# Rescheduling the per-group attention phase: Pool rotation placement, the buffer for the GLA output squares, and the vector engine's order of maxima and weights

A Trainium2 kernel in raw Bass, reviewed for correctness before it was run.

## The reference

~~~python
import math
import jax, jax.numpy as jnp
from jax import lax
import numpy as np
D_MODEL = 1024
BATCH = 1
SEQ = 512
DEPTH = 2
ROPE_THETA = 10000.0
NORM_EPS = 1e-6
BRANCH_W = D_MODEL // 2
N_BRANCH = 3
GLA_HEADS = 4
GLA_DV = BRANCH_W // GLA_HEADS
GLA_DK = GLA_DV // 2
GLA_RANK = 16
GLA_TAU = 16.0
GLA_CHUNK = 64
GLA_QK_W = GLA_HEADS * GLA_DK
DIFF_HEADS = 4
DIFF_D = BRANCH_W // (2 * DIFF_HEADS)
DIFF_QK_W = DIFF_HEADS * 2 * DIFF_D
DIFF_QBLOCK = 128
DIL_HEADS = 8
DIL_HD = BRANCH_W // DIL_HEADS
DIL_W = DIL_HEADS * DIL_HD
DIL_PATTERNS = ((128, 1), (512, 4), (2048, 16))
DIL_QBLOCK = 64
IN_SPLITS = (
    GLA_QK_W, GLA_QK_W, BRANCH_W, BRANCH_W, GLA_RANK, GLA_RANK,
    DIFF_QK_W, DIFF_QK_W, BRANCH_W, BRANCH_W,
    DIL_W, DIL_W, BRANCH_W, BRANCH_W,
    N_BRANCH * D_MODEL,
)
IN_COLS = sum(IN_SPLITS)
kernel_name = "hybrid_gla_diff_dilated_encoder"
def rms_norm(x, g):
    xf = x.astype(jnp.float32)
    y = xf * lax.rsqrt(jnp.mean(xf * xf, axis=-1, keepdims=True) + NORM_EPS)
    return (y * g.astype(jnp.float32)).astype(x.dtype)
def rope_tables(seq, dim):
    inv = 1.0 / (ROPE_THETA ** (jnp.arange(0, dim, 2, dtype=jnp.float32) / dim))
    ang = jnp.arange(seq, dtype=jnp.float32)[:, None] * inv[None, :]
    return jnp.cos(ang), jnp.sin(ang)
def apply_rope(x, cos, sin):
    x1, x2 = jnp.split(x.astype(jnp.float32), 2, axis=-1)
    return jnp.concatenate([x1 * cos - x2 * sin, x2 * cos + x1 * sin], axis=-1).astype(x.dtype)
def split_points():
    pts, acc = [], 0
    for s in IN_SPLITS[:-1]:
        acc += s
        pts.append(acc)
    return pts
def gla_one_direction(q, k, v, log_a):
    B, H, S, DK = q.shape
    DV = v.shape[-1]
    C = GLA_CHUNK
    N = S // C
    q = q.reshape(B, H, N, C, DK)
    k = k.reshape(B, H, N, C, DK)
    v = v.reshape(B, H, N, C, DV)
    b = jnp.cumsum(log_a.reshape(B, H, N, C, DK), axis=3)
    b_last = b[:, :, :, -1:, :]
    q_hat = q * jnp.exp(b)
    k_hat = k * jnp.exp(-b)
    tri = jnp.tril(jnp.ones((C, C), dtype=bool))
    att = jnp.where(tri, jnp.einsum('bhncd,bhnjd->bhncj', q_hat, k_hat), 0.0)
    o_intra = jnp.einsum('bhncj,bhnje->bhnce', att, v)
    k_end = k * jnp.exp(b_last - b)
    upd = jnp.einsum('bhncd,bhnce->nbhde', k_end, v)
    decay = jnp.moveaxis(jnp.exp(b_last[:, :, :, 0, :]), 2, 0)[..., None]
    def step(state, inp):
        d, u = inp
        return d * state + u, state
    _, s_in = lax.scan(step, jnp.zeros((B, H, DK, DV), q.dtype), (decay, upd))
    o_inter = jnp.einsum('bhncd,nbhde->bhnce', q_hat, s_in)
    return (o_intra + o_inter).reshape(B, H, S, DV)
def diff_attention(q, k, v, lam):
    B, H, _, S, d = q.shape
    nb = S // DIFF_QBLOCK
    qb = jnp.moveaxis(q.reshape(B, H, 2, nb, DIFF_QBLOCK, d), 3, 0)
    scale = d ** -0.5
    def block(qblk):
        s = jnp.einsum('bhtqd,bhtkd->bhtqk', qblk, k, preferred_element_type=jnp.float32) * scale
        p = jax.nn.softmax(s, axis=-1)
        w = p[:, :, 0] - lam * p[:, :, 1]
        return jnp.einsum('bhqk,bhke->bhqe', w.astype(v.dtype), v)
    o = lax.map(block, qb)
    return jnp.moveaxis(o, 0, 2).reshape(B, H, S, 2 * d)
def dilated_window_attention(q, k, v, dilation, half):
    B, H, S, hd = q.shape
    Sr = S // dilation
    bq = math.gcd(DIL_QBLOCK, Sr)
    nb = Sr // bq
    L = bq + 2 * half
    def to_classes(t):
        return t.reshape(B, H, Sr, dilation, hd).transpose(0, 1, 3, 2, 4)
    qc, kc, vc = to_classes(q), to_classes(k), to_classes(v)
    pad = ((0, 0), (0, 0), (0, 0), (half, half), (0, 0))
    kp = jnp.pad(kc, pad)
    vp = jnp.pad(vc, pad)
    idx = (jnp.arange(nb) * bq)[:, None] + jnp.arange(L)[None, :]
    kb = kp[:, :, :, idx, :]
    vb = vp[:, :, :, idx, :]
    qb = qc.reshape(B, H, dilation, nb, bq, hd)
    s = jnp.einsum('bhrnqd,bhrnld->bhrnql', qb, kb, preferred_element_type=jnp.float32) * (hd ** -0.5)
    rel = jnp.arange(L)[None, :] - half - jnp.arange(bq)[:, None]
    src = idx[:, None, :] - half
    valid = (jnp.abs(rel) <= half)[None] & (src >= 0) & (src < Sr)
    s = jnp.where(valid, s, -1e30)
    lse = jax.nn.logsumexp(s, axis=-1)
    p = jnp.exp(s - lse[..., None])
    o = jnp.einsum('bhrnql,bhrnld->bhrnqd', p.astype(v.dtype), vb)
    o = o.reshape(B, H, dilation, Sr, hd).transpose(0, 1, 3, 2, 4).reshape(B, H, S, hd)
    lse = lse.reshape(B, H, dilation, Sr).transpose(0, 1, 3, 2).reshape(B, H, S)
    return o, lse
def hybrid_layer(x, layer, cos_b, sin_b, cos_c, sin_c, norm_g, w_in, gla_gate_up, gla_gate_b,
                 gla_norm_g, diff_lambda, diff_norm_g, w_branch, w_out):
    B, S, _ = x.shape
    f32 = jnp.float32
    h = rms_norm(x, norm_g)
    proj = jnp.einsum('bsd,dc->bsc', h, w_in)
    (a_q, a_k, a_v, a_g, a_lf, a_lb,
     b_q, b_k, b_v, b_g,
     c_q, c_k, c_v, c_g, merge) = jnp.split(proj, split_points(), axis=-1)
    def heads(t, n):
        return t.reshape(B, S, n, -1).transpose(0, 2, 1, 3)
    qa = heads(a_q, GLA_HEADS).astype(f32) * (GLA_DK ** -0.5)
    ka = heads(a_k, GLA_HEADS).astype(f32)
    va = heads(a_v, GLA_HEADS).astype(f32)
    la_f = heads(jax.nn.log_sigmoid((a_lf @ gla_gate_up[0] + gla_gate_b[0]).astype(f32)) / GLA_TAU, GLA_HEADS)
    la_b = heads(jax.nn.log_sigmoid((a_lb @ gla_gate_up[1] + gla_gate_b[1]).astype(f32)) / GLA_TAU, GLA_HEADS)
    flip = lambda t: jnp.flip(t, axis=2)
    o_a = gla_one_direction(qa, ka, va, la_f) + flip(gla_one_direction(flip(qa), flip(ka), flip(va), flip(la_b)))
    o_a = rms_norm(o_a.transpose(0, 2, 1, 3), gla_norm_g).reshape(B, S, BRANCH_W).astype(x.dtype)
    y_a = o_a * jax.nn.silu(a_g)
    qb = apply_rope(b_q.reshape(B, S, DIFF_HEADS, 2, DIFF_D).transpose(0, 2, 3, 1, 4), cos_b, sin_b)
    kb = apply_rope(b_k.reshape(B, S, DIFF_HEADS, 2, DIFF_D).transpose(0, 2, 3, 1, 4), cos_b, sin_b)
    vb = heads(b_v, DIFF_HEADS)
    lam_init = 0.8 - 0.6 * math.exp(-0.3 * layer)
    dl = diff_lambda.astype(f32)
    lam = jnp.exp(jnp.sum(dl[0] * dl[1])) - jnp.exp(jnp.sum(dl[2] * dl[3])) + lam_init
    o_b = diff_attention(qb, kb, vb, lam)
    o_b = rms_norm(o_b.transpose(0, 2, 1, 3), diff_norm_g) * (1.0 - lam_init)
    y_b = o_b.reshape(B, S, BRANCH_W).astype(x.dtype) * jax.nn.silu(b_g)
    qc = apply_rope(heads(c_q, DIL_HEADS), cos_c, sin_c)
    kc = apply_rope(heads(c_k, DIL_HEADS), cos_c, sin_c)
    vc = heads(c_v, DIL_HEADS)
    outs, lses = [], []
    for window, dil in DIL_PATTERNS:
        o_g, lse_g = dilated_window_attention(qc, kc, vc, dil, window // (2 * dil))
        outs.append(o_g)
        lses.append(lse_g)
    wts = jax.nn.softmax(jnp.stack(lses, axis=0), axis=0)
    o_c = jnp.einsum('gbhs,gbhsd->bhsd', wts, jnp.stack(outs, axis=0).astype(f32))
    y_c = o_c.transpose(0, 2, 1, 3).reshape(B, S, BRANCH_W).astype(x.dtype) * jax.nn.silu(c_g)
    y = jnp.stack([y_a, y_b, y_c], axis=2)
    z = jnp.einsum('bsgw,gwd->bsgd', y, w_branch)
    gates = jax.nn.sigmoid(merge.reshape(B, S, N_BRANCH, D_MODEL))
    mixed = jnp.sum(gates * z, axis=2)
    return x + jnp.einsum('bsd,de->bse', mixed, w_out)
def setup_inputs(seed: int = 0) -> dict:
    key = jax.random.key(seed)
    ks = jax.random.split(key, 12)
    nrm = jax.random.normal
    return {
        "x": nrm(ks[0], (BATCH, SEQ, D_MODEL), jnp.float32),
        "norm_g": 1.0 + 0.02 * nrm(ks[1], (DEPTH, D_MODEL), jnp.float32),
        "w_in": nrm(ks[2], (DEPTH, D_MODEL, IN_COLS), jnp.float32) * D_MODEL ** -0.5,
        "gla_gate_up": nrm(ks[3], (DEPTH, 2, GLA_RANK, GLA_QK_W), jnp.float32) * GLA_RANK ** -0.5,
        "gla_gate_b": 0.02 * nrm(ks[4], (DEPTH, 2, GLA_QK_W), jnp.float32),
        "gla_norm_g": 1.0 + 0.02 * nrm(ks[5], (DEPTH, GLA_DV), jnp.float32),
        "diff_lambda": 0.1 * nrm(ks[6], (DEPTH, 4, DIFF_D), jnp.float32),
        "diff_norm_g": 1.0 + 0.02 * nrm(ks[7], (DEPTH, 2 * DIFF_D), jnp.float32),
        "w_branch": nrm(ks[8], (DEPTH, N_BRANCH, BRANCH_W, D_MODEL), jnp.float32) * BRANCH_W ** -0.5,
        "w_out": nrm(ks[9], (DEPTH, D_MODEL, D_MODEL), jnp.float32) * D_MODEL ** -0.5,
        "final_norm_g": 1.0 + 0.02 * nrm(ks[10], (D_MODEL,), jnp.float32),
    }
def reference(x, norm_g, w_in, gla_gate_up, gla_gate_b, gla_norm_g, diff_lambda, diff_norm_g,
              w_branch, w_out, final_norm_g):
    S = x.shape[1]
    cos_b, sin_b = rope_tables(S, DIFF_D)
    cos_c, sin_c = rope_tables(S, DIL_HD)
    for layer in range(DEPTH):
        x = hybrid_layer(x, layer, cos_b, sin_b, cos_c, sin_c, norm_g[layer], w_in[layer],
                         gla_gate_up[layer], gla_gate_b[layer], gla_norm_g[layer],
                         diff_lambda[layer], diff_norm_g[layer], w_branch[layer], w_out[layer])
    return rms_norm(x, final_norm_g)
_drawn_inputs = setup_inputs
def setup_inputs(seed=0):
    import zlib
    import numpy as np
    out = dict(_drawn_inputs(seed))
    spreads = {}
    factors = {'gla_gate_b': 8.0, 'gla_norm_g': 6.054, 'diff_norm_g': 8.0, 'final_norm_g': 2.918}
    for name, (base, spread) in spreads.items():
        noise = np.random.default_rng([zlib.crc32(name.encode()), seed]).standard_normal(out[name].shape)
        drawn = base * np.exp(spread * noise) if base else spread * noise
        out[name] = __import__('jax').numpy.asarray(drawn.astype(out[name].dtype))
    for name, factor in factors.items():
        out[name] = (out[name] * factor).astype(out[name].dtype)
    return out
~~~

## The kernel before

This version passed the check below.

Parts that the change does not touch are left out, as marked.

~~~python
import math
from contextlib import ExitStack
import numpy as np
import concourse.bass as bass
from concourse import mybir
F32 = mybir.dt.float32
F32R = mybir.dt.float32r
U32 = mybir.dt.uint32
ACT = mybir.ActivationFunctionType
ALU = mybir.AluOpType
AX_X = mybir.AxisListType.X
P = 128
DEPTH, S, D = 2, 512, 1024
KT = D // P
QB = S // P
NG = 4
DK, DV = 64, 128
RANK = 16
CH = 64
NC = S // CH
HD = 64
THETA, EPS = 10000.0, 1e-6
PATTERNS = ((128, 1), (512, 4), (2048, 16))
TAU = 16.0
TILES = ["v0", "v1", "v2", "v3", "a", "bq", "bk", "cq", "ck", "ag", "bg", "cg", "m0", "m1", "m2", "m3", "m4", "m5"]
NT = len(TILES)
T = {name: n for n, name in enumerate(TILES)}
UNIT_TILES = TILES[4:]
GU = 3 + len(UNIT_TILES)
ROWS_LAYER = 1 + NG * GU + 12 + 8
BRANCH_ROW, OUT_ROW = 1 + NG * GU, 1 + NG * GU + 12
RAW = 3
LOADS_FIRST = [len([n for n in range(4) if (n + 1) % RAW == s]) for s in range(RAW)]
LOADS_GROUP = [len(range(s, GU, RAW)) for s in range(RAW)]
LOADS_LAYER = [LOADS_FIRST[s] + NG * LOADS_GROUP[s] + len([c for c in range(3, 20) if (c + 2) % RAW == s]) for s in range(RAW)]
assert sum(LOADS_LAYER) == ROWS_LAYER
SLOT = [1, 2, 0, 3, 0, 1, 2, 3, 0, 1, 2, 3, 0, 1, 2, 0, 3]
VALUES = ["bv", "cv", "av"]
assert len(SLOT) == GU and (GU - 3) % RAW == 2
SPLIT = 4
OUT_SLOT = [3, 1, 2, 0]
BRANCH_SLOTS = 3
LAYER_TILES = 1 + NG * NT + 24 + 8
BRANCH_TILE, OUT_TILE = 1 + NG * NT, 1 + NG * NT + 24
FILLERS = ["cg", "m0", "m1", "m2", "m3", "m4", "m5"]
BY_DVE = ["ag", "bg", "cg"]
BY_ACT = [n for n in TILES if n not in BY_DVE]
C_NG, C_GA, C_GD, C_DL, C_LI, NPAR = 0, 8, 9, 10, 266, 268
# ... lines 49 to 77 left out
def freed_by(u):
    return 4 if u < 3 else T[UNIT_TILES[u - 3]] + 1
def q_of(n, head):
    return 6 * n + head
# ... lines 82 to 87 left out
def build(nc, x_d, w_d, par_d, up_d, fin_d, cos_d, sin_d, lmask_d, cmask_d, gmask_d, ident_d, out_d, gate_d, xkeep_d):
    with ExitStack() as ctx:
        def sb(name, shape, dt=F32):
            return ctx.enter_context(nc.sbuf_tensor(name, shape, dt))
        def bank(name):
            return ctx.enter_context(nc.psum_tensor(name, [P, S], F32))
        def sig(name, per, credit=0):
            return Signal(ctx.enter_context(nc.semaphore(name)), per, credit)
# ... lines 96 to 107 left out
        up = sb("up", [P, P + 1])
        sc = sb("sc", [P, 8])
        with nc.sbuf_tensor("group", [P, 3 * NG, S], F32) as group:
            pass
        yl = sb("yl", [P, 3 * NG, S], F32R)
        v = group[:, 0:3, :].rearrange("p a s -> p (a s)").rearrange("p (b c) -> p b c", b=QB)
        sg = group[:, 3:6, :]
        cum = group[:, 6, :]
        rest = group[:, 7, :]
# ... lines 117 to 120 left out
        junk = rr[:, 1, 0:HD]
        sqa, sqb = rest, cum
        sq_high, sq_low = yl[:, 8, :], yl[:, 9, :]
        low = sb("low", [2 * RANK, S])
        total = sb("total", [P, NC])
# ... lines 126 to 149 left out
        turn = [bank("turn0"), bank("turn1")]
        obank, mbank = bank("obank"), bank("mbank")
        zbanks = score + turn + [obank, mbank]
        s_x = [sig(f"s_x{n}", 16) for n in range(4)]
        s_const = sig("s_const", 16 * 7)
# ... lines 155 to 183 left out
        wt_ready = sig("wt_ready", 12, 1)
        sq_done = sig("sq_done", 2)
        sq_high_done = sig("sq_high_done", 2)
        r_done = sig("r_done", 1)
        act_grp = sig("act_grp", 4)
# ... lines 189 to 201 left out
        w_ready = sig("w_ready", 12)
        y_read = sig("y_read", 3, 1)
        sq_low_done = sig("sq_low_done", 2)
        s_mean = sig("s_mean", 0)
        dve_grp = sig("dve_grp", 35)
# ... lines 207 to 227 left out
        def free_of(name, L, i):
            if name in BY_DVE:
                return dve_free.at(L, len(BY_DVE) * i + (BY_DVE.index(name) + 1))
            return act_free.at(L, len(BY_ACT) * i + (BY_ACT.index(name) + 1))
        def high_of_y(L, k):
            return yh_ab.at(L, k + 1) if k < 2 * NG else yh_c.at(L, k - 2 * NG + 1)
        def rows_of(head):
            return slice(HD * head, HD * head + HD)
        def low_parts(eng, t, n, head):
            own, other = rows_of(head), rows_of(1 - head)
            return eng.tensor_tensor(yh[other, q_of(n, head):low_of(n, head) + 1:4, :], t[own, 0:2, :],
                                     yh[own, q_of(n, head):high_of(n, head) + 1:2, :].bitcast(F32), ALU.subtract)
        def apart(eng):
            eng.sem_inc(s_passed.sem, 1)
        @block.sync
        def _(sp):
# ... lines 244 to 249 left out
            with sp.Fori(0, DEPTH) as L:
                sp.wait_ge(*y_read.at(L * NG, 0))
                sp.dma_start(par[:, :], par_d[L, :, :]).then_inc(s_par.sem, 16)
                for n in range(RAW + 1):
# ... lines 254 to 261 left out
                    sp.dma_start(up[:, :], up_d[L * NG + i, :, :]).then_inc(s_up.sem, 16)
                    for j in range(GU):
                        last = 4 + j - RAW if j >= RAW else 4 + max(n for n in range(GU) if n % RAW == j) - GU
                        sp.wait_ge(*split_done.at(L, i * GU + (last + 1)))
                        unit(L, i * GU + (4 + j), arrival(4 + j)[0])
                for row in range(BRANCH_ROW + RAW, ROWS_LAYER):
                    sp.wait_ge(*split_done.at(L, row - RAW + 1))
                    unit(L, row, arrival(row)[0])
                    if row == BRANCH_ROW + 8:
                        sp.wait_ge(*tile_done.at(L, BRANCH_TILE + 1))
                        sp.wait_ge(*x_kept.at(L + 1, 0))
                        sp.dma_start(x[:, :, :], xkeep_d).then_inc(x_back.sem, 16)
            for k in range(KT):
                sp.wait_ge(*out_ready.at(0, k + 1))
                sp.dma_start(out_d[:, k, :], y[:, k, :]).then_inc(s_out.sem, 16)
            sp.wait_ge(*s_out.at(0, 16 * KT))
        @block.gpsimd
        def _(pool):
            pool.sem_inc(split_done.sem, RAW)
            def split(L, i, n, slot, free):
                s, per_group, count = arrival(n)
                src = raw_w[:, s, :, :]
                pool.wait_ge(*loaded[s].at(L, 16 * (i * per_group + count)))
                pool.wait_ge(*tile_done.at(L, free))
                apart(pool)
                pool.tensor_scalar(wh[:, slot, :, :], src, 1.0, 1.0, ALU.mult, ALU.mult).then_inc(pool_high.sem, 1)
                pool.wait_ge(*pool_high.at(L, i * GU + (n + 1)))
                apart(pool)
                for k in range(0, KT, KT // 2):
                    half = slice(k, k + KT // 2)
                    ins = pool.tensor_tensor(wl[:, slot, half, :], src[:, half, :], wh[:, slot, half, :].bitcast(F32), ALU.subtract)
                ins.then_inc(split_done.sem, 1)
            with pool.Fori(0, DEPTH) as L:
                for n in range(4):
                    split(L, 0, n, OUT_SLOT[n], OUT_TILE + 5 + n - LAYER_TILES)
                for k in range(1, KT, 2):
                    pool.wait_ge(*hh_ready.at(L, k + 1))
                    apart(pool)
                    pool.tensor_tensor(hl[:, k, :], six[:, k % 6, :], hh[:, k, :].bitcast(F32), ALU.subtract).then_inc(h_odd.sem, 1)
                def tiles(i):
                    G = L * NG + i
                    grp = Chain(pool, pool_grp, G)
                    for u in range(3, GU):
                        if u == 3 + UNIT_TILES.index("m0"):
                            pool.wait_ge(*swapped.at(G, 2 * 64))
                            apart(pool)
                            grp.did(pool.tensor_tensor(raw[:, :, :], raw[:, :, :], cos[:, :].unsqueeze(1).to_broadcast([P, 2, S]), ALU.mult))
                            grp.did(pool.tensor_tensor(rot[:, :, :], rot[:, :, :], sin[:, :].unsqueeze(1).to_broadcast([P, 2, S]), ALU.mult))
                            grp.last()
                            apart(pool)
                            pool.tensor_tensor(raw[:, :, :], raw[:, :, :], rot[:, :, :], ALU.add).then_inc(c_rotated.sem, 1)
                        if u == 3 + UNIT_TILES.index("m2"):
                            pool.wait_ge(*qk_high.at(G, 4))
                            pool.wait_ge(*split_done.at(L, i * GU + (u + 1)))
                            apart(pool)
                            grp.did(low_parts(pool, raw, 1, 0))
                            grp.last()
                            apart(pool)
                            low_parts(pool, raw, 1, 1).then_inc(c_parts.sem, 1)
                            pool.wait_ge(*c_parts.at(G, 1))
                        before = [t for t in range(u) if SLOT[t] == SLOT[u]]
                        split(L, i, 1 + u, SLOT[u], i * NT + (1 + (freed_by(before[-1]) if before else 0)))
                with pool.Fori(0, NG - 1) as i:
                    tiles(i)
                    for u in range(3):
                        last = max(t for t in range(GU) if SLOT[t] == SLOT[u])
                        split(L, i, 1 + GU + u, SLOT[u], i * NT + (1 + freed_by(last)))
                tiles(NG - 1)
                for c in range(12):
                    if c == BRANCH_SLOTS:
                        pool.wait_ge(*ab_normed.at((L + 1) * NG, 0))
                        apart(pool)
                        for k in range(2 * NG):
                            pool.tensor_scalar(yh[:, k, :], y[:, k, :], 1.0, 1.0, ALU.mult, ALU.mult).then_inc(yh_ab.sem, 1)
                    last = (NG - 1) * NT + 1 + freed_by(GU - 4 + c) if c < BRANCH_SLOTS else BRANCH_TILE + 2 * (c - BRANCH_SLOTS + 1)
                    split(L, 0, BRANCH_ROW + c, SLOT[c % BRANCH_SLOTS], last)
                for o in range(8):
                    last = BRANCH_TILE if o == 0 else BRANCH_TILE + 2 * (9 + o) if o < SPLIT else OUT_TILE + o - SPLIT + 1
                    split(L, 0, OUT_ROW + o, OUT_SLOT[o % SPLIT], last)
        @block.scalar
        def _(act):
            act.sem_inc(act_free.sem, 2)
            act.sem_inc(wt_ready.sem, 1)
            act.sem_inc(soft_ready.sem, 1)
            for s in range(2):
                act.sem_inc(gstored[s].sem, 16)
            act.wait_ge(*s_init.at(0, 1))
            def square_of_x(n, e):
                act.wait_ge(*x_ready.at(n - 1, e + 1))
                if e >= 6:
                    act.wait_ge(*xacc_done.at(n, e - 5))
                act.activation(six[:, sq_slot(e), :], x[:, e, :], ACT.Square).then_inc(xsq_done.sem, 1)
            def rsqrt_of_x(n):
                act.wait_ge(*xsum_done.at(n, 2))
                act.activation(rx, mbank[:, :], ACT.Ln, bias=cst[:, 0:1], scale=P / D).then_inc(act_pre.sem, 1)
                act.wait_ge(*act_pre.at(n, 1))
                act.activation(rx, rx, ACT.Exp, scale=-0.5).then_inc(xr_done.sem, 1)
# ... lines 359 to 364 left out
            with act.Fori(0, DEPTH) as L:
                rsqrt_of_x(L)
                act.wait_ge(*dve_pre.at(L, 2))
                act.activation(sc[:, 0:2], sc[:, 0:2], ACT.Exp).then_inc(lam_exp.sem, 1)
                for k in range(KT):
                    act.wait_ge(*t_ready.at(L, k + 1))
# ... lines 371 to 378 left out
                with act.Fori(0, NG) as i:
                    G = L * NG + i
# ... lines 381 to 439 left out
                    swap_halves("bk")
                    act.wait_ge(*a_read.at(G, 1))
                    unrotated(0, "cq")
                    high_parts(0)
                    unrotated(1, "ck")
                    copy_high(0)
                    act.wait_ge(*kturn_done.at(G, 1))
                    act.activation(kend[:, :, :], turn[0][:, :].rearrange("p (b c) -> p b c", b=QB), ACT.Copy).then_inc(kend_ready.sem, 1)
                    swap_halves("ck")
                    copy_low(0)
                    def tanh_gate(k, name):
                        have(name)
                        act.activation(sg[:, k, :], proj[T[name] % 2][:, :], ACT.Tanh, scale=0.5).then_inc(tanh_done.sem, 1)
                    def merge_gate(m):
                        have(f"m{m}")
                        act.wait_ge(*gstored[m % 2].at(G, 16 * (m // 2)))
                        free(act.activation(gstage[:, m % 2, :], proj[T[f"m{m}"] % 2][:, :], ACT.Tanh, scale=0.5))
                        act.wait_ge(*free_of(f"m{m}", L, i))
                        act.dma_start(gate_d[i * 6 + m, :, :], gstage[:, m % 2, :]).then_inc(gstored[m % 2].sem, 16)
                    def exp(j):
                        act.wait_ge(*max_ready.at(G, j + 1))
                        if j >= 4:
                            act.wait_ge(*w_ready.at(G, unit_of(j - 4) + 1))
                        src, k = (score[j % 2][:, :], 1.0) if j < 8 else (sneg[:, j % 2, :], -1.0)
                        act.activation(probs[:, j % 4, :], src, ACT.Exp, bias=negmax[:, j:j + 1], scale=k,
                                       accum_out=sums[:, j:j + 1]).then_inc(exp_done.sem, 1)
                    def turned(u):
                        act.wait_ge(*turn_done.at(G, u + 1))
                        if u == 4:
                            act.wait_ge(*out_done.at(G, 3))
                        q = (u if u < 4 else (u - 4) // 2) * P
                        act.activation((wt if u < 4 or u % 2 == 0 else wt1)[:, :, q:q + P], turn[u % 2][:, :].rearrange("p (k q) -> p k q", k=QB),
                                       ACT.Copy).then_inc(wt_ready.sem, 1)
                    tanh_gate(0, "ag")
                    tanh_gate(1, "bg")
                    exp(0)
                    exp(1)
                    for u in range(4):
                        exp(2 * u + 2)
                        exp(2 * u + 3)
                        if u == 0:
                            high_parts(1)
                            act.wait_ge(*out_done.at(G, 1))
                            act.activation(sqa[:, :], obank[:, :], ACT.Square).then_inc(sq_done.sem, 1)
                            act.activation(sq_high, obank[:, :], ACT.Square).then_inc(sq_high_done.sem, 1)
                        turned(u)
                        if u == 0:
                            copy_high(1)
                            tanh_gate(2, "cg")
                        if u == 1:
                            copy_low(1)
                        if u >= 2:
                            merge_gate(u - 2)
                    act.wait_ge(*out_done.at(G, 3))
                    act.activation(sqb[:, :], obank[:, :], ACT.Square).then_inc(sq_done.sem, 1)
                    act.wait_ge(*out_done.at(G, 2))
                    act.activation(sq_high, obank[:, :], ACT.Square).then_inc(sq_high_done.sem, 1)
                    for u in range(4, 10):
                        exp(u + 6)
                        turned(u)
                        if u == 5:
                            merge_gate(2)
                            act.wait_ge(*out_done.at(G, 2))
                            grp.did(act.activation(rr[:, 0, :], mbank[:, :], ACT.Ln, bias=cst[:, 0:1]))
                            act.wait_ge(*out_done.at(G, 4))
                            grp.did(act.activation(rr[:, 1, :], obank[:, :], ACT.Ln, bias=cst[:, 0:1]))
                            grp.last()
                            act.activation(rr[:, :, :], rr[:, :, :], ACT.Exp, scale=-0.5).then_inc(r_done.sem, 1)
                        if u == 7:
                            merge_gate(3)
                        if u == 9:
                            merge_gate(4)
                    turned(10)
                    turned(11)
                    merge_gate(5)
                    grp.close()
                act.wait_ge(*y_read.at((L + 1) * NG, 0))
                load_gates(0)
                load_gates(1)
                for k in range(2 * NG, 3 * NG):
                    act.activation(yh[:, k, :], y[:, k, :], ACT.Copy).then_inc(yh_c.sem, 1)
                for d in range(2, KT):
                    act.wait_ge(*mixed.at(L, d - 1))
                    load_gates(d)
                for s in range(2):
                    act.wait_ge(*gloaded[s].at(L + 1, 0))
                for e in range(KT):
# ... lines 527 to 529 left out
        def _(dve):
            dve.sem_inc(y_read.sem, 1)
            dve.sem_inc(z_read.sem, 6)
            dve.sem_inc(x_ready.sem, 8)
# ... lines 534 to 550 left out
            def normed(L, k, dst, g):
                return dve.scalar_tensor_tensor(dst, x[:, k, :], g[:, k:k + 1], rx, ALU.mult, ALU.mult)
            with dve.Fori(0, DEPTH) as L:
                chain = Chain(dve, dve_pre, L)
                dve.wait_ge(*s_par.at(L, 16))
                dl = par[:, C_DL:C_DL + 4 * HD].rearrange("p (n d) -> p n d", n=4)
                apart(dve)
                chain.did(dve.tensor_tensor_reduce(junk[:, :], dl[:, 0, :], dl[:, 1, :], 1.0, 0.0, ALU.mult, ALU.add, sc[:, 0:1]))
                chain.last()
                apart(dve)
                chain.did(dve.tensor_tensor_reduce(junk[:, :], dl[:, 2, :], dl[:, 3, :], 1.0, 0.0, ALU.mult, ALU.add, sc[:, 1:2]))
                dve.wait_ge(*xr_done.at(L, 1))
                def low_part(k):
                    dve.wait_ge(*hh_ready.at(L, k + 1))
                    dve.tensor_tensor(hl[:, k, :], six[:, k % 6, :], hh[:, k, :].bitcast(F32), ALU.subtract).then_inc(h_even.sem, 1)
                for k in range(KT):
                    if k >= 6:
# ... lines 568 to 572 left out
                dve.wait_ge(*lam_exp.at(L, 1))
                chain.did(dve.tensor_tensor(sc[:, 2:3], sc[:, 1:2], sc[:, 0:1], ALU.subtract))
                chain.last()
                chain.did(dve.tensor_tensor(sc[:, 2:3], sc[:, 2:3], par[:, C_LI:C_LI + 1], ALU.subtract))
                chain.did(dve.tensor_scalar(sc[:, 3:4], par[:, C_GA:C_GA + 1], 0.5, None, ALU.mult))
                chain.did(dve.tensor_scalar(sc[:, 4:5], par[:, C_GD:C_GD + 1], par[:, C_LI + 1:C_LI + 2], 0.5, ALU.mult, ALU.mult))
                chain.last()
                chain.close()
                apart(dve)
                with dve.Fori(0, NG) as i:
                    G = L * NG + i
# ... lines 584 to 591 left out
                    dve.wait_ge(*soft_ready.at(G, 1))
                    grp.did(dve.tensor_tensor(rest, rest, qhat, ALU.subtract))
                    grp.last()
                    f, b = slice(0, DK), slice(DK, P)
                    grp.did(dve.tensor_tensor_scan(cum[f, :], cmask[f, :], rest[f, :], 0.0, ALU.mult, ALU.add))
                    grp.did(dve.tensor_tensor_scan(cum[b, ::-1], cmask[b, ::-1], rest[b, ::-1], 0.0, ALU.mult, ALU.add))
                    grp.last()
                    cumc = cum.rearrange("p (n c) -> p n c", n=NC)
# ... lines 600 to 602 left out
                    dve.tensor_tensor(rest.rearrange("p (n c) -> p n c", n=NC),
                                      total[:, :].unsqueeze(2).to_broadcast([P, NC, CH]), cumc, ALU.subtract).then_inc(cum_ready.sem, 1)
                    dve.wait_ge(*free_of("a", L, i))
                    dve.wait_ge(*decay_done.at(G, 4))
                    for t, m in ((qhat, 0), (cum, 1), (rest, 1)):
                        ins = dve.tensor_tensor(t, raw[:, m, :], t, ALU.mult)
                    ins.then_inc(a_read.sem, 1)
                    dve.wait_ge(*swapped.at(G, 64))
                    grp.did(dve.tensor_tensor(raw_b[:, :, :], raw_b[:, :, :], cos[:, :].unsqueeze(1).to_broadcast([P, 2, S]), ALU.mult))
                    grp.did(dve.tensor_tensor(rot_b[:, :, :], rot_b[:, :, :], sin[:, :].unsqueeze(1).to_broadcast([P, 2, S]), ALU.mult))
                    grp.last()
                    dve.tensor_tensor(w[:, :, :], raw_b[:, :, :], rot_b[:, :, :], ALU.add).then_inc(b_rotated.sem, 1)
# ... lines 615 to 618 left out
                    def silu(k, name):
                        dve.wait_ge(*tanh_done.at(G, k + 1))
                        free(dve.scalar_tensor_tensor(sg[:, k, :], sg[:, k, :], 1.0, proj[T[name] % 2][:, :], ALU.add, ALU.mult))
                    silu(0, "ag")
                    dve.wait_ge(*glaatt_done.at(G, 1))
# ... lines 624 to 630 left out
                    dve.tensor_tensor(attsum[:, :], att[:, 0, :], att[:, 1, :], ALU.add).then_inc(att_ready.sem, 1)
                    def row_max(j):
                        dve.wait_ge(*score_done.at(G, j + 1))
                        if j < 8:
                            dve.tensor_reduce(negmax[:, j:j + 1], score[j % 2][:, :], AX_X, ALU.max, negate=True).then_inc(max_ready.sem, 1)
                        else:
                            b = (j - 8) // 2
                            if j >= 10:
                                dve.wait_ge(*exp_done.at(G, j - 1))
                            apart(dve)
                            dve.tensor_tensor_reduce(sneg[:, j % 2, :], score[j % 2][:, :], lmask[:, S - P - P * b:2 * S - P - P * b], -1.0, 3.0e38,
                                                     ALU.add, ALU.min, negmax[:, j:j + 1]).then_inc(max_ready.sem, 1)
                    row_max(0)
                    row_max(1)
                    silu(1, "bg")
                    dve.wait_ge(*upd_done.at(G, 1))
                    f, b = slice(0, DK), slice(DK, P)
                    def update(n):
                        return (mbank if n % 2 else turn[1])[:, (n // 2) * DV:(n // 2 + 1) * DV]
                    for n in range(NC - 1):
                        r = NC - 1 - n
                        if n:
                            grp.last()
                        dve.scalar_tensor_tensor(state[f, n + 1, :], state[f, n, :], decay[f, n:n + 1], update(n)[f, :], ALU.mult, ALU.add)
                        ins = dve.scalar_tensor_tensor(state[b, r - 1, :], state[b, r, :], decay[b, r:r + 1], update(r)[b, :], ALU.mult, ALU.add)
                        if n < NC - 2:
                            grp.did(ins)
                    ins.then_inc(state_ready.sem, 1)
                    def weights(u):
                        if u >= 2:
                            dve.wait_ge(*turn_done.at(G, u - 1))
                        if u < 4:
                            a, c = 2 * u, 2 * u + 1
                            dve.wait_ge(*exp_done.at(G, c + 1))
                            grp.did(dve.reciprocal(rs[:, a:a + 2], sums[:, a:a + 2]))
                            grp.last()
                            grp.did(dve.tensor_scalar(rs[:, c:c + 1], rs[:, c:c + 1], sc[:, 2:3], None, ALU.mult))
                            grp.did(dve.tensor_scalar(w[:, u % 2, :], probs[:, a % 4, :], rs[:, a:a + 1], None, ALU.mult))
                            grp.last()
                            dve.scalar_tensor_tensor(w[:, u % 2, :], probs[:, c % 4, :], rs[:, c:c + 1], w[:, u % 2, :],
                                                     ALU.mult, ALU.add).then_inc(w_ready.sem, 1)
                        else:
                            j = u + 4
                            dve.wait_ge(*exp_done.at(G, j + 1))
                            grp.did(dve.reciprocal(rs[:, j:j + 1], sums[:, j:j + 1]))
                            grp.last()
                            dve.tensor_scalar(w[:, u % 2, :], probs[:, j % 4, :], rs[:, j:j + 1], None, ALU.mult).then_inc(w_ready.sem, 1)
                    dve.wait_ge(*b_parts.at(G, 1))
                    for u in range(4):
                        row_max(2 * u + 2)
                        row_max(2 * u + 3)
                        weights(u)
                        if u == 0:
                            dve.wait_ge(*sq_done.at(G, 1))
                            dve.wait_ge(*sq_high_done.at(G, 1))
                            dve.tensor_tensor(sq_low, sqa[:, :], sq_high.bitcast(F32), ALU.subtract).then_inc(sq_low_done.sem, 1)
                            dve.scalar_tensor_tensor(y[:, i, :], obank[:, :], sc[:, 3:4], sg[:, 0, :], ALU.mult, ALU.mult).then_inc(y_read.sem, 1)
                        if u == 1:
                            silu(2, "cg")
                    row_max(10)
                    weights(4)
                    dve.wait_ge(*sq_done.at(G, 2))
                    dve.wait_ge(*sq_high_done.at(G, 2))
                    dve.tensor_tensor(sq_low, sqb[:, :], sq_high.bitcast(F32), ALU.subtract).then_inc(sq_low_done.sem, 1)
                    dve.scalar_tensor_tensor(y[:, NG + i, :], obank[:, :], sc[:, 4:5], sg[:, 1, :], ALU.mult, ALU.mult).then_inc(y_read.sem, 1)
                    for u in range(5, 12):
                        if u < 10:
                            row_max(u + 6)
                        weights(u)
                        if u == 8:
                            dve.wait_ge(*r_done.at(G, 1))
                            dve.wait_ge(*y_read.at(G, 2))
                            grp.did(dve.tensor_tensor(y[:, i, :], y[:, i, :], rr[:, 0, :], ALU.mult))
                            dve.tensor_tensor(y[:, NG + i, :], y[:, NG + i, :], rr[:, 1, :], ALU.mult).then_inc(ab_normed.sem, 1)
                    dve.wait_ge(*out_done.at(G, 5))
                    dve.scalar_tensor_tensor(y[:, 2 * NG + i, :], mbank[:, :], 0.5, sg[:, 2, :], ALU.mult, ALU.mult).then_inc(y_read.sem, 1)
                    dve.wait_ge(*y_read.at(G, 3))
                    grp.close()
                for k in range(3 * NG):
                    dve.wait_ge(*high_of_y(L, k))
                    dve.tensor_tensor(yl[:, k, :], y[:, k, :], yh[:, k, :].bitcast(F32), ALU.subtract).then_inc(yl_ready.sem, 1)
                mix = Chain(dve, dve_mix, L)
                for d in range(KT):
                    dve.wait_ge(*gloaded[d % 2].at(L, 16 * (d // 2 + 1)))
                    for g in range(3):
                        zt = 3 * d + g
                        dve.wait_ge(*tile_done.at(L, BRANCH_TILE + zt + 1))
                        if g == 0 and d:
                            dve.wait_ge(*mixed.at(L, d))
                        dst = za[:, 0, :] if g == 0 else za[:, 1, :]
                        if g == 2:
                            mix.last()
                        dve.scalar_tensor_tensor(dst, gates[:, d % 2, g, :], 1.0, zbanks[zt % 6][:, :], ALU.add, ALU.mult).then_inc(z_read.sem, 1)
                        if g == 1:
                            dve.wait_ge(*z_read.at(L, zt + 1))
                            mix.did(dve.tensor_tensor(za[:, 0, :], za[:, 0, :], za[:, 1, :], ALU.add))
                    dve.wait_ge(*z_read.at(L, 3 * d + 3))
                    mix.did(dve.tensor_tensor(hh[:, d, :], za[:, 0, :], za[:, 1, :], ALU.add))
                    mix.did(dve.tensor_tensor(za[:, 0, :], za[:, 0, :], za[:, 1, :], ALU.add))
                    mix.last()
                    dve.tensor_tensor(hl[:, d, :], za[:, 0, :], hh[:, d, :].bitcast(F32), ALU.subtract).then_inc(mixed.sem, 1)
                mix.close()
                dve.wait_ge(*x_back.at(L, 16))
                for e in range(KT):
                    dve.wait_ge(*tile_done.at(L, OUT_TILE + e + 1))
                    dve.scalar_tensor_tensor(x[:, e, :], proj[e % 2][:, :], 0.5, x[:, e, :], ALU.mult, ALU.add).then_inc(x_ready.sem, 1)
                    if e >= 2:
                        add_square(L + 1, e - 1)
                dve.wait_ge(*x_ready.at(L + 1, 0))
                apart(dve)
            dve.wait_ge(*xr_done.at(DEPTH, 1))
            for k in range(KT):
                normed(DEPTH, k, y[:, k, :], fin).then_inc(out_ready.sem, 1)
        @block.tensor
        def _(pe):
            pe.sem_inc(tile_done.sem, LAYER_TILES)
            pe.wait_ge(*s_mean.at(0, 1))
            def x_mean(n):
                pe.wait_ge(*xacc_done.at(n, KT - 2))
                pe.matmul(mbank[:, :], mean[:, :].bitcast(F32), six[:, sq_slot(0), :], start=True, stop=False).then_inc(xsum_done.sem, 1)
                pe.wait_ge(*xsq_done.at(n, KT))
                pe.matmul(mbank[:, :], mean[:, :].bitcast(F32), six[:, sq_slot(KT - 1), :], start=False, stop=True).then_inc(xsum_done.sem, 1)
            def product(dst, slot, ks):
                for k in ks:
# ... lines 755 to 759 left out
            with pe.Fori(0, DEPTH) as L:
# ... lines 761 to 772 left out
                with pe.Fori(0, NG) as i:
                    G = L * NG + i
# ... lines 775 to 781 left out
                    def project(name, ks=range(KT)):
                        t, u = T[name], 3 + UNIT_TILES.index(name)
                        if 0 in ks:
                            arrived(u)
# ... lines 786 to 823 left out
                    for n in range(NC):
                        r = slice(CH * (n % 2), CH * (n % 2) + CH)
                        dst = (mbank if n % 2 else turn[1])[:, (n // 2) * DV:(n // 2 + 1) * DV]
                        last = pe.matmul(dst, kend[r, n // 2, :], v[r, n // 2, 0:DV], start=(n < 2), stop=(n >= NC - 2), skip_group_check=True)
                    last.then_inc(upd_done.sem, 1)
# ... lines 829 to 851 left out
                    def values(ready, done, *products):
                        pe.wait_ge(*wt_ready.at(G, ready))
                        for k in range(QB):
                            for dst, cols, weights in products:
                                last = pe.matmul(dst, v[:, k, cols], weights[:, k, :], start=(k == 0), stop=(k == QB - 1))
                        last.then_inc(done.sem, 1)
                    def mean_of(dst, n):
                        pe.wait_ge(*sq_high_done.at(G, n))
                        pe.matmul(dst[:, :], mean[:, :], sq_high, start=True, stop=False)
                        pe.wait_ge(*sq_low_done.at(G, n))
                        pe.matmul(dst[:, :], mean[:, :], sq_low, start=False, stop=True).then_inc(out_done.sem, 1)
                    scores(0)
                    fill(4)
# ... lines 865 to 867 left out
                    for b in range(QB):
                        t = slice(P * b, P * b + P)
                        pe.matmul(obank[:, t], v[:, b, 0:DV], attsum[:, t], start=(b == 0), stop=False, skip_group_check=True)
                        for n in (2 * b, 2 * b + 1):
                            t = slice(CH * n, CH * n + CH)
                            last = pe.matmul(obank[:, t], state[:, n, :], qhat[:, t], start=False, stop=(n == NC - 1), skip_group_check=True)
                    last.then_inc(out_done.sem, 1)
                    turn_weights(0)
                    for u in range(1, 4):
                        scores(u + 1)
                        fill(5)
                        if u == 1:
                            mean_of(mbank, 1)
                        turn_weights(u)
                    fill(3)
                    values(4, out_done, (obank[:, :], slice(P, 2 * P), wt))
                    for u in range(4, 10):
                        if u % 2 == 0:
# ... lines 886 to 888 left out
                        if u == 5:
                            pe.wait_ge(*y_read.at(G, 2))
                            mean_of(obank, 2)
                    fill(4)
                    turn_weights(10)
# ... lines 894 to 896 left out
                    pe.wait_ge(*r_done.at(G, 1))
                    values(12, out_done, (mbank[0:HD, :], slice(2 * P, 2 * P + HD), wt),
                           (mbank[HD:P, :], slice(2 * P + HD, 3 * P), wt1))
                with pe.Fori(0, 2) as half:
                    for c in range(6):
# ... lines 902 to 956 left out
def stream(w_in, w_branch, w_out):
# ... lines 958 to 960 left out
    for i in range(NG):
        for name in VALUES:
            order.append(np.arange(P) + at[name] + P * i)
        for name in UNIT_TILES:
            if name == "a":
                order.append(np.concatenate([np.arange(DK) + at[t] + DK * i for t in ("aq", "ak")]))
# ... lines 967 to 1000 left out
def kernel(x, norm_g, w_in, gla_gate_up, gla_gate_b, gla_norm_g, diff_lambda, diff_norm_g, w_branch, w_out, final_norm_g):
# ... lines 1002 to 1007 left out
    arrays = {
        "x_t": np.ascontiguousarray(x.reshape(S, KT, P).transpose(2, 1, 0)),
        "weights": stream(w_in, w_branch, w_out),
        "params": parameters(norm_g, gla_norm_g, diff_lambda, diff_norm_g),
        "decay_w": decay_projections(gla_gate_up, gla_gate_b),
# ... lines 1013 to 1016 left out
    args = [nc.dram_tensor(n, a.shape, mybir.dt.from_np(a.dtype), kind="ExternalInput").ap() for n, a in arrays.items()]
    out = nc.dram_tensor("out_t", (P, KT, S), F32, kind="ExternalOutput").ap()
    gate_scratch = nc.dram_tensor("gate_scratch", (3 * KT, P, S), F32, kind="Internal").ap()
    x_scratch = nc.dram_tensor("x_scratch", (P, KT, S), F32, kind="Internal").ap()
# ... lines 1021 to 1024 left out
~~~

## The change

The change shortens vector and scalar engine stalls in the group loop. Pool splits the `m0` weights before it does the C-branch rotation, so the tensor engine's filler work is not starved. The first square of the GLA output goes to the idle PSUM bank `mbank` instead of SBUF, because the scalar engine writes PSUM faster. The vector engine issues each `weights(u)` ahead of the next `row_max` calls, and it handles the GLA square residual one step later.

~~~diff
--- before.py
+++ after.py
@@ -301,9 +301,9 @@
                 def tiles(i):
                     G = L * NG + i
                     grp = Chain(pool, pool_grp, G)
                     for u in range(3, GU):
-                        if u == 3 + UNIT_TILES.index("m0"):
+                        if u == 3 + UNIT_TILES.index("m1"):
                             pool.wait_ge(*swapped.at(G, 2 * 64))
                             apart(pool)
                             grp.did(pool.tensor_tensor(raw[:, :, :], raw[:, :, :], cos[:, :].unsqueeze(1).to_broadcast([P, 2, S]), ALU.mult))
                             grp.did(pool.tensor_tensor(rot[:, :, :], rot[:, :, :], sin[:, :].unsqueeze(1).to_broadcast([P, 2, S]), ALU.mult))
@@ -479,9 +479,9 @@
                         exp(2 * u + 3)
                         if u == 0:
                             high_parts(1)
                             act.wait_ge(*out_done.at(G, 1))
-                            act.activation(sqa[:, :], obank[:, :], ACT.Square).then_inc(sq_done.sem, 1)
+                            act.activation(mbank[:, :], obank[:, :], ACT.Square).then_inc(sq_done.sem, 1)
                             act.activation(sq_high, obank[:, :], ACT.Square).then_inc(sq_high_done.sem, 1)
                         turned(u)
                         if u == 0:
                             copy_high(1)
@@ -675,29 +675,32 @@
                             grp.did(dve.reciprocal(rs[:, j:j + 1], sums[:, j:j + 1]))
                             grp.last()
                             dve.tensor_scalar(w[:, u % 2, :], probs[:, j % 4, :], rs[:, j:j + 1], None, ALU.mult).then_inc(w_ready.sem, 1)
                     dve.wait_ge(*b_parts.at(G, 1))
-                    for u in range(4):
+                    row_max(2)
+                    row_max(3)
+                    weights(0)
+                    for u in range(1, 4):
+                        weights(u)
+                        if u == 1:
+                            dve.wait_ge(*sq_done.at(G, 1))
+                            dve.wait_ge(*sq_high_done.at(G, 1))
+                            dve.tensor_tensor(sq_low, mbank[:, :], sq_high.bitcast(F32), ALU.subtract).then_inc(sq_low_done.sem, 1)
+                            dve.scalar_tensor_tensor(y[:, i, :], obank[:, :], sc[:, 3:4], sg[:, 0, :], ALU.mult, ALU.mult).then_inc(y_read.sem, 1)
                         row_max(2 * u + 2)
                         row_max(2 * u + 3)
-                        weights(u)
-                        if u == 0:
-                            dve.wait_ge(*sq_done.at(G, 1))
-                            dve.wait_ge(*sq_high_done.at(G, 1))
-                            dve.tensor_tensor(sq_low, sqa[:, :], sq_high.bitcast(F32), ALU.subtract).then_inc(sq_low_done.sem, 1)
-                            dve.scalar_tensor_tensor(y[:, i, :], obank[:, :], sc[:, 3:4], sg[:, 0, :], ALU.mult, ALU.mult).then_inc(y_read.sem, 1)
                         if u == 1:
                             silu(2, "cg")
+                    weights(4)
                     row_max(10)
-                    weights(4)
                     dve.wait_ge(*sq_done.at(G, 2))
                     dve.wait_ge(*sq_high_done.at(G, 2))
                     dve.tensor_tensor(sq_low, sqb[:, :], sq_high.bitcast(F32), ALU.subtract).then_inc(sq_low_done.sem, 1)
                     dve.scalar_tensor_tensor(y[:, NG + i, :], obank[:, :], sc[:, 4:5], sg[:, 1, :], ALU.mult, ALU.mult).then_inc(y_read.sem, 1)
                     for u in range(5, 12):
+                        weights(u)
                         if u < 10:
                             row_max(u + 6)
-                        weights(u)
                         if u == 8:
                             dve.wait_ge(*r_done.at(G, 1))
                             dve.wait_ge(*y_read.at(G, 2))
                             grp.did(dve.tensor_tensor(y[:, i, :], y[:, i, :], rr[:, 0, :], ALU.mult))
~~~

## The check

The check is the build for the chip, then a run in the instruction-level simulator with its race detector on. The run must end, and the outputs must be finite and agree with the reference within bounds. The ways it can end:

A. it passes
B. a data race: two accesses to the same memory (SBUF, PSUM or DRAM) that nothing orders, a PSUM bank conflict among them
C. a semaphore race: a wait that different increments can meet, or an increment or clear that is not ordered with a wait and can change what the wait sees
D. deadlock or hang: instructions wait on each other for ever, whether the build finds the cycle, the simulator stops, or the run times out
E. NaN or inf turns up in an output or on the way
F. wrong values: finite, but they differ from the reference by more than the check allows
G. a read of memory that was never written or still holds another tile's data, or an access out of bounds
H. the build refuses the kernel: no space, an operand or instruction that the hardware rules do not allow, or a check of the builder such as low-precision accumulation
I. the chip stops the program with an error

## The review, before the run

**`mbank` as the square buffer (least trusted).** ACT now runs `act.activation(mbank[:, :], obank[:, :], ACT.Square)` and then writes `sq_high`. DVE reads the bank in `dve.tensor_tensor(sq_low, mbank[:, :], sq_high.bitcast(F32), ALU.subtract)`, after `sq_done` 1 and `sq_high_done` 1.

The same bank is the destination of `mean_of(mbank, 1)`, which the diff does not touch. That function waits for `sq_high_done.at(G, 1)` and at once issues `pe.matmul(dst[:, :], mean[:, :], sq_high, start=True, stop=False)` into `mbank`. Only the second matmul waits for `sq_low_done`. So one increment of `sq_high_done` releases both the DVE read and the PE overwrite of the same 128 x 512 bank. Before the change the first operand was `sqa`, an SBUF tile, so the early first matmul was harmless.

Could something earlier in PE's stream order it behind the DVE read?
- After `out_done` 1, PE runs `turn_weights(0)`. It needs `w_ready` 1 from `weights(0)`, which precedes the read.
- `scores(2)` rewrites both score banks and needs `exp_done` up to 4. ACT supplies that before the squares.
- `fill(5)` would help only if it reached `m1`. That tile shares `proj[1]` with `cg`, and DVE frees `cg` in `silu(2, "cg")`, after the read. There are 7 x 8 = 56 filler steps. The visible calls are 4, 5+5+5, 3 and 4. Five steps in each of the six later trips makes exactly 56, and this agrees with `merge_gate(2)` at `u == 5` (step 32). The `fill(5)` at `u == 1` then covers steps 4 to 8: the rest of `cg` and one step of `m0`. `m0` needs only `bg` freed, which DVE did earlier.

DVE's first signals after the read are `sq_low_done`, `y_read` and `max_ready` 5. None is awaited before the first mean matmul. Moving the read behind `weights(1)` makes DVE later still. This is an unordered read and write in the first group of the first layer. The Trainium skill's PSUM page says such an overlap of PE and VectorE on one bank and quadrant is also a bank collision. If PE wins, `sq_low` becomes a mean minus `sq_high`.

**Earlier use of `mbank`.** The state updates read it before `state_ready`, and the inter-chunk products that lead to `out_done` 1 use that state. ACT's new write is therefore behind those reads. The previous group's use ends with `y_read` 3.

**Operand rules.** ACT reads and writes fp32 PSUM. The DVE subtract has one PSUM input and one SBUF input. Both are legal.

**Pool move.** `m0` is `u` = 11 in `SLOT` 3, last used by `u` = 7 (`ck`), so its split needs no rotated data. `m1` needs slot 0, last held by `ag`. The rotation still waits `swapped` 128 and still precedes the `m2` block that waits `qk_high` 4. No cycle found.

**DVE order.** `weights(1)` needs `exp_done` 4, supplied by `row_max(3)`. `weights(2)` needs `exp_done` 6, supplied by `row_max(5)` one trip earlier. `weights(4)` and `weights(5)` need `exp_done` 9 and 10, supplied by `row_max(8)` and `row_max(9)` at `u == 3`. `weights(6)` needs `row_max(10)`, which is earlier. The `turn_done` waits name older turns. `exp(j)` waits on `w_ready` of the unit of `j - 4`, already issued. No deadlock.

**Counts.** Maxima 0 to 15 and weights 0 to 11 are each still issued once. `sq_done`, `sq_high_done` and `sq_low_done` stay at 2 per group and `y_read` at 3. The `grp.did` calls are unchanged in number.

**Second square.** `sqb` stays in SBUF and `mean_of(obank, 2)` is preceded by `y_read` 2, so that pass is safe.

Chances: A 6%, B 86%, C 1%, D 3%, E 1%, F 2%, G 0.5%, H 0.5%, I 0%.

Forecast: B.

## The result

The version failed with a data race.

~~~text
PsumBankConflict: PSUM bank conflict (core 0): PE WRITE(mbank) and the earlier DVE READ(mbank) both use PSUM bank 7, partitions 0-31, and nothing orders them: the earlier instruction is DVE instruction #79 and engine PE is only synchronized with DVE instructions through #74. Two engines may not access one 2048-byte PSUM bank within the same 32-partition quadrant at the same time, reads included and whether or not their bytes overlap (here partitions 0-127 on DVE and 0-127 on PE): the bank is one single-ported RAM per partition and the hardware does not arbitrate. On trn2 the NEFF runs to completion and NRT reports TRAINIUM_NC_ERROR_TYPE_PSUM_COLLISION (NRT_EXEC_COMPLETED_WITH_ERR, code 1004), a colliding read can return corrupted data and a colliding Activation or DVE write is mostly dropped; measured for every pairing of a PE write, an Activation read or write and a DVE read or write in one block, clean across quadrants and across banks. Order the two with a semaphore wait, or put them on different banks. (neuron-cc's scheduler fences such pairs, in a pass concourse does not run; Tile serializes the accesses to each PSUM bank.)
Prior Instruction I-2355 : DVE TensorTensor wait:S[sq_high_done]>=R[DVE_tmp_2351] out=[dt.float32r@yl_set+4608:[[6144, 128], [1, 512]]] in=[dt.float32@mbank_set:[[512, 128], [1, 512]], dt.float32@yl_set+4096:[[6144, 128], [1, 512]]] op=AluOpType.subtract  update:S[sq_low_done]++1
Current Instruction I-3546 :  PE Matmult wait:S[sq_high_done]>=R[PE_tmp_3543] out=[dt.float32@mbank_set:[[512, 128], [1, 512]]] in=[dt.float32r@yl_set+4096:[[6144, 128], [1, 512]], dt.float32r@mean_set:[[128, 128], [1, 128]]] start_tensor_calc=True stop_tensor_calc=False tile_size=(128, 128) tile_position=(0, 0) 
~~~

## The repair

A later version passed the same check. Against the failing version:

~~~diff
--- before.py
+++ after.py
@@ -853,21 +853,20 @@
                             last = pe.transpose(turn[u % 2][:, P * k:P * k + P], w[:, u % 2, P * k:P * k + P], ident[:, :])
                         last.then_inc(turn_done.sem, 1)
                     def values(ready, done, *products):
                         pe.wait_ge(*wt_ready.at(G, ready))
                         for k in range(QB):
                             for dst, cols, weights in products:
                                 last = pe.matmul(dst, v[:, k, cols], weights[:, k, :], start=(k == 0), stop=(k == QB - 1))
                         last.then_inc(done.sem, 1)
                     def mean_of(dst, n):
-                        pe.wait_ge(*sq_high_done.at(G, n))
+                        pe.wait_ge(*sq_low_done.at(G, n))
                         pe.matmul(dst[:, :], mean[:, :], sq_high, start=True, stop=False)
-                        pe.wait_ge(*sq_low_done.at(G, n))
                         pe.matmul(dst[:, :], mean[:, :], sq_low, start=False, stop=True).then_inc(out_done.sem, 1)
                     scores(0)
                     fill(4)
                     scores(1)
                     fill(5)
                     pe.wait_ge(*state_ready.at(G, 1))
                     for b in range(QB):
                         t = slice(P * b, P * b + P)
                         pe.matmul(obank[:, t], v[:, b, 0:DV], attsum[:, t], start=(b == 0), stop=False, skip_group_check=True)
~~~

## Why

**The fault.** The change gave `mbank` a new user. ACT now writes the first square with `act.activation(mbank[:, :], obank[:, :], ACT.Square)`. DVE reads it back in `dve.tensor_tensor(sq_low, mbank[:, :], sq_high.bitcast(F32), ALU.subtract)`.

`mbank` was already the destination of `mean_of(mbank, 1)` on PE. In that function the wait was `pe.wait_ge(*sq_high_done.at(G, n))`. It was followed at once by `pe.matmul(dst[:, :], mean[:, :], sq_high, start=True, stop=False)`. The wait on `sq_low_done`, which DVE raises when the subtract completes, stood between the first and the second matmul.

While the square lived in `sqa`, an SBUF tile, that order was sound: the first matmul needs only `sq_high`, and nobody was reading `mbank`. Once the square moved, the first matmul can overwrite data that DVE is still to read.

**The order of events.**
1. ACT writes the square to `mbank`, then `sq_high`, and raises `sq_high_done`.
2. DVE's subtract waits on `sq_done` and `sq_high_done`, then reads `mbank`.
3. PE's first mean matmul also waits on `sq_high_done`, then writes all of `mbank`.

The tool message shows this pair. Both printed instructions carry `wait:S[sq_high_done]`. The DVE one reads `mbank_set` and updates `sq_low_done`. The PE one writes `mbank_set` with `stop_tensor_calc=False`, so it is the first matmul of the pair.

The message puts the read at DVE instruction #79 and PE's knowledge of DVE at #74. A `weights(u)` call with `u < 4` issues four DVE operations: a reciprocal, two `tensor_scalar` and one `scalar_tensor_tensor`. In the new order `weights(1)` stands directly before the subtract. If separate waits are not numbered, #75 to #78 are `weights(1)` and #74 is the last operation of `weights(0)`, the one that raises `w_ready`. This numbering is inferred; it is not printed.

**The repair.** One function changes. `pe.wait_ge(*sq_low_done.at(G, n))` moves in front of the first matmul and replaces the wait on `sq_high_done`. The subtract raises `sq_low_done`, so PE cannot write `mbank` until that read has completed.

Dropping the `sq_high_done` wait loses nothing. DVE waited for that count before the subtract, so `sq_low_done` implies it. It likewise implies `sq_done`, which covers ACT's write of the bank.

This is a cure: a real wait on the reader's completion now stands before the write. Its price is that the first mean matmul no longer runs ahead of the subtract.

`mean_of(obank, 2)` gets the same wait but did not need it. PE already waits `y_read` 2 there, and DVE raises that with the instruction after its second subtract.

**What the repair leaves in place.** The repair keeps Pool's rotation at `m1`, ACT's square in `mbank`, and DVE's new order of `row_max` and `weights`. The repaired version passed with all of them. Moving the subtract behind `weights(1)` widens the window. By the visible code, leaving it behind `weights(0)` would not have ordered the pair either (not run).

**Not settled.** The message names no loop trip. It does not show whether the two accesses would have overlapped in time, or in which order they would have landed. Sending the square back to `sqa` would also remove the conflict (not run).

## On a chip

Yes, it could do harm: the Trainium skill's page "PSUM — Partial Sum Buffer" reports that a TensorE write and a VectorE access that meet on one bank and quadrant raise `PSUM_COLLISION`, and that colliding reads mostly get wrong data. By the code, a matmul that wins outright would also replace the square before the subtract reads it, which spoils `sq_low`. No chip run of this kernel is shown, so how often the two would meet is open.

## The review in hindsight

The review was right, in both letter and cause. The deciding step was to look up every user of the bank that received the moved buffer, including the unchanged `mean_of`. From there it saw that "one increment of `sq_high_done` releases both the DVE read and the PE overwrite". The two printed instructions, each with `wait:S[sq_high_done]`, confirm it.

It then asked whether PE's earlier waits could order the pair by another path, and found that `w_ready` 1 from `weights(0)` precedes the read and that no DVE signal after the read is awaited in time. That fits the message's #74 against #79.

The claim "an unordered read and write in the first group of the first layer" follows from the code, but the message names no trip. The filler arithmetic was off: the repair's diff prints a `fill(5)` after `scores(1)`, in lines that the review did not have. By the review's own counting the `fill(5)` at `u == 1` then covers steps 9 to 13, not 4 to 8. At eight steps a tile that still stops short of `m1`, so the conclusion it supported held.

## What to carry to other kernels

When a temporary moves into a buffer that already has a later writer, list that writer's waits again: one that covered its inputs may not cover the new reader of its destination. Two engines released by the same semaphore increment are not ordered with each other by it. The later writer must wait, directly or through a chain of other waits, on a signal that the reader's engine raises on completion of the read, of a later compute instruction or of a drain. In PSUM, check this by bank and quadrant, since a read on one engine beside a write on another is already a conflict there.
